# A change to a kernel

A Trainium2 kernel in Tile. Each change is traced through the code before it is run; then its result is given, and at the end why.

## The inputs

From the reference program:

~~~python
D_MODEL = 2048
BATCH = 1
SEQ = 512
DEPTH = 1
D_SSM = D_MODEL
SSM_HEAD_DIM = 64
N_SSM_HEADS = D_SSM // SSM_HEAD_DIM
SSM_GROUPS = 4
D_STATE = 128
CONV_WIDTH = 4
CONV_PAD = (2, 1)
CHUNK = 128
D_XBC = D_SSM + 2 * SSM_GROUPS * D_STATE
N_ATTN_HEADS = D_MODEL // 128
QK_NOPE_DIM = 128
QK_ROPE_DIM = 64
V_HEAD_DIM = 128
D_ATTN = N_ATTN_HEADS * V_HEAD_DIM
Q_LORA = 3 * D_MODEL // 8
KV_LORA = D_MODEL // 4
Q_BLOCK = 128
ROPE_THETA = 10000.0
EPS = 1e-6
D_IN = D_SSM + D_XBC + 2 * N_SSM_HEADS + Q_LORA + KV_LORA + QK_ROPE_DIM + D_ATTN + 2 * D_MODEL
kernel_name = "bidir_hybrid_ssd_mla_gated_merge"
_drawn_inputs = setup_inputs
def setup_inputs(seed: int = 0) -> dict:
    key = jax.random.key(seed)
    ks = jax.random.split(key, 24)
    f32 = jnp.float32
    def nrm(k, shape, fan_in):
        return jax.random.normal(k, shape, f32) * (fan_in ** -0.5)
    def gain(k, shape):
        return 1.0 + 0.02 * jax.random.normal(k, shape, f32)
    def a_log(k):
        return jnp.log(jax.random.uniform(k, (DEPTH, N_SSM_HEADS), f32, minval=1.0, maxval=16.0))
    def dt_bias(k):
        lo, hi = math.log(0.001), math.log(0.1)
        dt = jnp.exp(jax.random.uniform(k, (DEPTH, N_SSM_HEADS), f32) * (hi - lo) + lo)
        return dt + jnp.log(-jnp.expm1(-dt))
    x = jax.random.normal(ks[0], (BATCH, SEQ, D_MODEL), f32)
    offsets = jax.random.randint(ks[1], (BATCH, 1), 0, 4096, dtype=jnp.int32)
    positions = (jnp.arange(SEQ, dtype=jnp.int32)[None, :] + offsets).astype(jnp.int32)
    return {
        "x": x,
        "positions": positions,
        "norm_w": gain(ks[2], (DEPTH, D_MODEL)),
        "w_in": nrm(ks[3], (DEPTH, D_MODEL, D_IN), D_MODEL),
        "conv_w": nrm(ks[4], (DEPTH, CONV_WIDTH, D_XBC), CONV_WIDTH),
        "conv_b": 0.02 * jax.random.normal(ks[5], (DEPTH, D_XBC), f32),
        "a_log_fwd": a_log(ks[6]),
        "a_log_bwd": a_log(ks[7]),
        "dt_bias_fwd": dt_bias(ks[8]),
        "dt_bias_bwd": dt_bias(ks[9]),
        "d_skip": gain(ks[10], (DEPTH, N_SSM_HEADS)),
        "ssm_norm_w": gain(ks[11], (DEPTH, D_SSM)),
        "q_norm_w": gain(ks[12], (DEPTH, Q_LORA)),
        "w_uq": nrm(ks[13], (DEPTH, Q_LORA, N_ATTN_HEADS * (QK_NOPE_DIM + QK_ROPE_DIM)), Q_LORA),
        "kv_norm_w": gain(ks[14], (DEPTH, KV_LORA)),
        "w_ukv": nrm(ks[15], (DEPTH, KV_LORA, N_ATTN_HEADS * (QK_NOPE_DIM + V_HEAD_DIM)), KV_LORA),
        "w_proj_ssm": nrm(ks[16], (DEPTH, D_SSM, D_MODEL), D_SSM),
        "w_proj_attn": nrm(ks[17], (DEPTH, D_ATTN, D_MODEL), D_ATTN),
        "w_out": nrm(ks[18], (DEPTH, D_MODEL, D_MODEL), D_MODEL),
        "final_norm_w": gain(ks[19], (D_MODEL,)),
    }
def setup_inputs(seed=0):
    import zlib
    import numpy as np
    out = dict(_drawn_inputs(seed))
    spreads = {}
    factors = {'norm_w': 3.88,
     'conv_b': 29.896,
     'd_skip': 64.0,
     'ssm_norm_w': 49.088,
     'q_norm_w': 8.0,
     'w_uq': 2.819,
     'kv_norm_w': 8.0,
     'final_norm_w': 8.487}
    for name, (base, spread) in spreads.items():
        noise = np.random.default_rng([zlib.crc32(name.encode()), seed]).standard_normal(out[name].shape)
        drawn = base * np.exp(spread * noise) if base else spread * noise
        out[name] = __import__('jax').numpy.asarray(drawn.astype(out[name].dtype))
    for name, factor in factors.items():
        out[name] = (out[name] * factor).astype(out[name].dtype)
    return out
~~~

## The kernel

This version passes the check below.

~~~python
import math
from collections import deque
import numpy as np
import concourse.bacc as bacc
import concourse.bass as bass
import concourse.tile as tile
from concourse import mybir
from concourse.bass_utils import run_bass_kernel_spmd
F32 = mybir.dt.float32
F32R = mybir.dt.float32r
I32 = mybir.dt.int32
AF = mybir.ActivationFunctionType
ALU = mybir.AluOpType
AX = mybir.AxisListType
P = 128
D = 2048
SEQ = 512
KT = D // P
TT = SEQ // P
GROUPS = 4
HPG = 8
NH = 32
CW = 4
QL = 768
KL = 512
AH = 16
SCALE = 1.0 / math.sqrt(192.0)
EPS = 1e-6
C_SSM, C_XBC, C_DT, C_QA, C_KVA, C_KR, C_ZA, C_GS, C_GA = 0, 2048, 5120, 5184, 5952, 6464, 6528, 8576, 10624
T_DT = 0
T_XBC = 1
T_Z = T_XBC + 24
T_QA = T_Z + 16
T_KVA = T_QA + 6
T_ZA = T_KVA + 4
T_GS = T_ZA + 16
T_GA = T_GS + 16
N_TILES = T_GA + 16
V_NORM, V_CW, V_CB, V_SN, V_QN, V_KN, V_DTB, V_ALOG = 0, 16, 112, 136, 152, 158, 162, 163
N_VEC = 164
K_ID, K_ONE, K_LE, K_GE, K_GT, K_LT, K_INV = 0, 128, 256, 384, 512, 640, 768
N_CST = 769
TWO_PI = 2.0 * math.pi
def _split_const(v, bits):
    parts, rest = [], v
    for b in bits:
        e = math.floor(math.log2(abs(rest)))
        q = 2.0 ** (e - b + 1)
        part = math.floor(rest / q) * q
        parts.append(part)
        rest -= part
    parts.append(float(np.float32(rest)))
    return parts
PI_PARTS = _split_const(TWO_PI, (11, 11))
MAGIC = 1.5 * 2.0 ** 23
class Ctx:
    pass
def build(tc, a):
    nc = tc.nc
    act, dve, pool, pe = nc.scalar, nc.vector, nc.gpsimd, nc.tensor
    opened = {}
    def open_pool(name, bufs=1, side="left", **kw):
        cm = tc.tile_pool(name=name, bufs=bufs, side=side, **kw)
        p = cm.__enter__()
        opened[name] = cm
        return p
    def close_pool(name):
        opened.pop(name).__exit__(None, None, None)
    manual = tc.manual_schedule(engines={mybir.EngineType.PE})
    manual.__enter__()
    cm_ps = tc.tile_pool(name="ps", bufs=1, space=bass.MemoryType.PSUM)
    ps = cm_ps.__enter__()
    cm_dr = tc.tile_pool(name="dr", bufs=1, space=bass.MemoryType.DRAM)
    dr = cm_dr.__enter__()
    gp = open_pool("gp")
    wp = open_pool("wp")
    zs_d = [dr.tile([P, SEQ], F32, name=f"zs_d{i}") for i in range(16)]
    gs_d = [dr.tile([P, SEQ], F32, name=f"gs_d{i}") for i in range(16)]
    ga_d = [dr.tile([P, SEQ], F32, name=f"ga_d{i}") for i in range(16)]
    y_d = [dr.tile([P, SEQ], F32, name=f"y_d{i}") for i in range(16)]
    o_d = [dr.tile([P, SEQ], F32, name=f"o_d{i}") for i in range(16)]
    cst = gp.tile([P, N_CST], F32, name="cst")
    vec = gp.tile([P, N_VEC], F32, name="vec")
    act.dma_start(cst, a["cst"])
    act.dma_start(vec, a["vec"])
    ident = cst[:, K_ID:K_ID + P]
    ones = cst[:, K_ONE:K_ONE + P]
    m_le = cst[:, K_LE:K_LE + P]
    m_ge = cst[:, K_GE:K_GE + P]
    m_gt = cst[:, K_GT:K_GT + P]
    m_lt = cst[:, K_LT:K_LT + P]
    def mm(n="mm"):
        return ps.tile([P, SEQ], F32, tag="mm", bufs=3, name=n)
    def pa(n="pa"):
        return ps.tile([P, SEQ], F32, tag="pa", bufs=2, name=n)
    def pb(n="pb"):
        return ps.tile([P, SEQ], F32, tag="pb", bufs=2, name=n)
    def pc(n="pc"):
        return ps.tile([P, SEQ], F32, tag="pc", bufs=1, name=n)
    def wchunk(src, n, eng=None):
        raw = wp.tile([P, 1024], F32, tag="wraw", bufs=3, name="wraw")[:, :n]
        nc.sync.dma_start(raw, src)
        h = wp.tile([P, 1024], F32R, tag="wh", bufs=3, name="wh")[:, :n]
        l = wp.tile([P, 1024], F32R, tag="wl", bufs=3, name="wl")[:, :n]
        act.copy(h, raw)
        (eng or dve).tensor_sub(l, raw, h.bitcast(F32))
        return h, l
    def mm3(out, wh, wl, xh, xl, start, stop):
        pe.matmul(out, wh, xh, start=start, stop=False)
        pe.matmul(out, wh, xl, start=False, stop=False)
        pe.matmul(out, wl, xh, start=False, stop=stop)
    def gemm(out, chunks, xh, xl):
        total = sum(c[2] for c in chunks)
        for src, k0, nk in chunks:
            h, l = wchunk(src, nk * P)
            for k in range(nk):
                mm3(out, h[:, k * P:(k + 1) * P], l[:, k * P:(k + 1) * P],
                    xh[:, k0 + k, :], xl[:, k0 + k, :], k0 + k == 0, k0 + k == total - 1)
        return out
    def small_rsqrt(v, n, new):
        t = new("rt")
        act.activation(t, v, AF.Sqrt)
        r = new("rr")
        dve.reciprocal(r, t)
        dve.tensor_mul(t, r, r)
        dve.tensor_mul(t, t, v)
        dve.tensor_scalar(t, t, -0.5, 1.5, ALU.mult, ALU.add)
        dve.tensor_mul(r, r, t)
        return r
    hp = open_pool("hp", side="right")
    h_h = hp.tile([P, KT, SEQ], F32R, name="h_h")
    h_l = hp.tile([P, KT, SEQ], F32R, name="h_l")
    xp = open_pool("xp", side="right")
    xs_t = []
    for t in range(TT):
        xt = xp.tile([P, D], F32, name=f"xt{t}")
        nc.sync.dma_start(xt, a["x"][t * P:(t + 1) * P, :])
        scr = xp.tile([P, D], F32, tag="scr", bufs=1, name="scr")
        ss = xp.tile([P, 1], F32, name=f"ss{t}")
        act.activation(scr, xt, AF.Square, accum_out=ss)
        v = xp.tile([P, 1], F32, name=f"v{t}")
        dve.tensor_scalar(v, ss, 1.0 / D, EPS, ALU.mult, ALU.add)
        r = small_rsqrt(v, 1, lambda n: xp.tile([P, 1], F32, name=f"x{n}{t}"))
        dve.tensor_scalar_mul(xt, xt, r)
        xs_t.append(xt)
    for k in range(KT):
        tp = pb()
        for t in range(TT):
            pe.transpose(tp[:, t * P:(t + 1) * P], xs_t[t][:, k * P:(k + 1) * P], ident)
        nw = vec[:, V_NORM + k:V_NORM + k + 1]
        act.activation(h_h[:, k, :], tp, AF.Copy, scale=nw)
        dve.scalar_tensor_tensor(h_l[:, k, :], tp, nw, h_h[:, k, :].bitcast(F32), ALU.mult, ALU.subtract)
    close_pool("xp")
    def win(tile_i):
        return [(a["wi"][tile_i, 0], 0, 8), (a["wi"][tile_i, 1], 8, 8)]
    def in_gemm(tile_i, n="mm"):
        return gemm(mm(n), win(tile_i), h_h, h_l)
    sp = open_pool("sp", reuse_waits="tile")
    krp = open_pool("krp", side="right", reuse_waits="tile")
    kraw = krp.tile([P, SEQ], F32, name="kraw")
    dtp = in_gemm(T_DT, "dtp")
    kr_d = dr.tile([64, SEQ], F32, name="kr_d")
    act.copy(kraw[64:128, :], dtp[64:128, :])
    act.dma_start(kr_d, kraw[64:128, :])
    close_pool("krp")
    mgt_r = sp.tile([P, P], F32R, name="mgt_r")
    mlt_r = sp.tile([P, P], F32R, name="mlt_r")
    act.copy(mgt_r, m_gt)
    act.copy(mlt_r, m_lt)
    dsk = sp.tile([P, NH], F32, name="dsk")
    act.dma_start(dsk, a["dsk"].broadcast_to([P, NH]))
    dtT = sp.tile([P, TT, 64], F32, name="dtT")
    daT = sp.tile([P, TT, 64], F32, name="daT")
    da_h = sp.tile([P, TT, 64], F32R, name="da_h")
    da_l = sp.tile([P, TT, 64], F32R, name="da_l")
    ex = sp.tile([P, 2, 2, TT, NH], F32, name="ex")
    wst = sp.tile([P, 2, TT, NH], F32, name="wst")
    dec = sp.tile([P, TT, 64], F32, name="dec")
    dq = open_pool("dq", side="right", reuse_waits="tile")
    H2 = 64
    v = dq.tile([H2, SEQ], F32, name="v")
    act.activation(v, dtp[0:H2, :], AF.Identity, bias=vec[0:H2, V_DTB:V_DTB + 1])
    e = dq.tile([H2, SEQ], F32, name="e")
    dve.scalar_tensor_tensor(e, v, -1.0, v, ALU.mult, ALU.min)
    act.activation(e, e, AF.Exp)
    an = dq.tile([H2, 1], F32, name="an")
    act.activation(an, vec[0:H2, V_ALOG:V_ALOG + 1], AF.Exp)
    d2 = dq.tile([H2, SEQ], F32, name="d2")
    dve.tensor_scalar(d2, e, 2.0, None, ALU.add)
    rc = dq.tile([H2, SEQ], F32, name="rc")
    dve.reciprocal(rc, d2)
    dve.tensor_mul(e, e, rc)
    u = dq.tile([H2, SEQ], F32, name="u")
    dve.tensor_mul(u, e, e)
    pl = dq.tile([H2, SEQ], F32, name="pl")
    dve.tensor_scalar_mul(pl, u, 1.0 / 19.0)
    for c in (17, 15, 13, 11, 9, 7, 5, 3):
        dve.scalar_tensor_tensor(pl, pl, 1.0 / c, u, ALU.add, ALU.mult)
    dve.scalar_tensor_tensor(pl, pl, 1.0, e, ALU.add, ALU.mult)
    dve.tensor_scalar_max(v, v, 0.0)
    dt64 = dq.tile([P, SEQ], F32, name="dt64")
    dve.scalar_tensor_tensor(dt64[0:H2, :], pl, 2.0, v, ALU.mult, ALU.add)
    da64 = dq.tile([H2, SEQ], F32, name="da64")
    dve.tensor_scalar(da64, dt64[0:H2, :], an, -1.0, ALU.mult, ALU.mult)
    act.copy(dt64[H2:P, :], da64)
    tp = pb()
    for c in range(TT):
        pe.transpose(tp[:, c * P:(c + 1) * P], dt64[:, c * P:(c + 1) * P], ident)
    tpv = tp.rearrange("p (c k) -> p c k", c=TT)
    act.copy(dtT, tpv[:, :, 0:64])
    act.copy(daT, tpv[:, :, 64:128])
    act.copy(da_h, daT)
    dve.tensor_sub(da_l, daT, da_h.bitcast(F32))
    sm = pa()
    smv = sm.rearrange("p (k d c h) -> p k d c h", k=2, d=2, c=TT)
    for kk, dd, mask in ((0, 0, m_le), (0, 1, m_ge), (1, 0, m_gt), (1, 1, m_lt)):
        pe.matmul(smv[:, kk, dd], mask, daT[:, :, dd * NH:(dd + 1) * NH], start=True, stop=True)
    act.activation(ex.rearrange("p k d c h -> p (k d c h)"), sm, AF.Exp)
    tot = pb()
    pe.matmul(tot[:, 0:256], ones, daT.rearrange("p c h -> p (c h)"), start=True, stop=True)
    act.activation(dec.rearrange("p c h -> p (c h)"), tot[:, 0:256], AF.Exp)
    for dd in range(2):
        dve.tensor_mul(wst[:, dd], ex[:, 1, dd], dtT[:, :, dd * NH:(dd + 1) * NH])
    close_pool("dq")
    def r_sum(sq, n, new):
        rp = pc("rp")
        pe.matmul(rp, ones, sq, start=True, stop=True)
        vv = new("vv")
        dve.tensor_scalar(vv, rp, 1.0 / n, EPS, ALU.mult, ALU.add)
        return small_rsqrt(vv, SEQ, new)
    class Fill:
        def __init__(self):
            self.q = deque()
            self.done = set()
        def add(self, key, gen):
            self.q.append((key, gen))
        def step(self):
            key, gen = self.q[0]
            try:
                return next(gen)
            except StopIteration:
                self.q.popleft()
                self.done.add(key)
                return 0
        def run(self, n):
            while n > 0 and self.q:
                n -= self.step()
        def until(self, key):
            while key not in self.done:
                self.step()
        def all(self):
            while self.q:
                self.step()
    def gemm_steps(out, chunks, xh, xl):
        total = sum(c[2] for c in chunks)
        for src, k0, nk in chunks:
            h, l = wchunk(src, nk * P)
            for k in range(nk):
                mm3(out, h[:, k * P:(k + 1) * P], l[:, k * P:(k + 1) * P],
                    xh[:, k0 + k, :], xl[:, k0 + k, :], k0 + k == 0, k0 + k == total - 1)
                yield 3
    fill = Fill()
    def gate_gen(tile_i, fn, dst):
        p_ = mm("gp")
        yield from gemm_steps(p_, win(tile_i), h_h, h_l)
        g_ = gp.tile([P, SEQ], F32, tag="st", bufs=3, name="gate")
        act.activation(g_, p_, fn)
        act.dma_start(dst, g_)
    gates = deque()
    for t0, fn, dst in ((T_ZA, AF.Silu, zs_d), (T_GS, AF.Sigmoid, gs_d), (T_GA, AF.Sigmoid, ga_d)):
        for i in range(16):
            gates.append((t0 + i, fn, dst[i]))
    sw = open_pool("sw", reuse_waits="tile")
    def tmp2(name, n=SEQ):
        return sw.tile([P, SEQ], F32, tag="t", bufs=9, name=name)
    def conv_silu(pst, ch, o):
        w = lambda k: vec[:, V_CW + ch * CW + k:V_CW + ch * CW + k + 1]
        acc = tmp2("cacc")
        act.activation(acc, pst, AF.Identity, bias=vec[:, V_CB + ch:V_CB + ch + 1], scale=w(2))
        dve.scalar_tensor_tensor(acc[:, 2:SEQ], pst[:, 0:SEQ - 2], w(0), acc[:, 2:SEQ], ALU.mult, ALU.add)
        dve.scalar_tensor_tensor(acc[:, 1:SEQ], pst[:, 0:SEQ - 1], w(1), acc[:, 1:SEQ], ALU.mult, ALU.add)
        dve.scalar_tensor_tensor(acc[:, 0:SEQ - 1], pst[:, 1:SEQ], w(3), acc[:, 0:SEQ - 1], ALU.mult, ALU.add)
        act.activation(o, acc, AF.Silu)
        return o
    def bc_heads(t, n):
        return t.unsqueeze(2).broadcast_to([P, t.shape[1], n])
    def flat(t):
        return t.rearrange("p h k -> p (h k)")
    def heads8(t):
        return t.rearrange("p (h k) -> p h k", h=HPG)
    def z_gen(g, ct, zs):
        p_ = mm("zp")
        yield from gemm_steps(p_, win(T_Z + 4 * g + ct), h_h, h_l)
        act.activation(zs[:, ct, :], p_, AF.Silu)
    pending = []
    def ssd_group(g):
        hs = slice(g * HPG, (g + 1) * HPG)
        BT = sw.tile([P, SEQ], F32, tag="BT", name="BT")
        CT = sw.tile([P, SEQ], F32, tag="CT", name="CT")
        b_h = sw.tile([P, TT, P], F32R, tag="b_h", name="b_h")
        b_l = sw.tile([P, TT, P], F32R, tag="b_l", name="b_l")
        c_h = sw.tile([P, SEQ], F32R, tag="c_h", name="c_h")
        c_l = sw.tile([P, SEQ], F32R, tag="c_l", name="c_l")
        xT = sw.tile([P, TT, SEQ], F32, tag="xT", name="xT")
        xTh = xT.rearrange("p c (h k) -> p c h k", h=HPG)
        def transposed(src):
            tp = pb()
            for c in range(TT):
                pe.transpose(tp[:, c * P:(c + 1) * P], src[:, c * P:(c + 1) * P], ident)
            return tp
        def post_b():
            tp = transposed(BT)
            act.copy(flat(b_h), tp)
            dve.tensor_sub(flat(b_l), tp, flat(b_h).bitcast(F32))
        def post_x(ct, xs):
            def f():
                tp = transposed(xs)
                act.copy(xT[:, :, ct * P:(ct + 1) * P], tp.rearrange("p (c k) -> p c k", c=TT))
            return f
        conv_silu(in_gemm(T_XBC + 6 * g + 4), 16 + g, BT)
        while pending:
            pending.pop(0)()
        conv_silu(in_gemm(T_XBC + 6 * g + 5), 20 + g, CT)
        post_b()
        act.copy(c_h, CT)
        pool.tensor_sub(c_l, CT, c_h.bitcast(F32))
        prev = None
        for ct in range(4):
            xs = conv_silu(in_gemm(T_XBC + 6 * g + ct), 4 * g + ct, tmp2("xs"))
            if prev:
                prev()
            prev = post_x(ct, xs)
        zs = sw.tile([P, 4, SEQ], F32, tag="zs", name="zs")
        for ct in range(4):
            fill.add(("z", g, ct), z_gen(g, ct, zs))
        for _ in range(12):
            fill.add("gate", gate_gen(*gates.popleft()))
        left = [16 * 48, 17]
        def gap():
            n = left[0] // left[1]
            left[0] -= n
            left[1] -= 1
            fill.run(n)
        gap()
        prev()
        yo = sw.tile([P, TT, SEQ], F32, tag="yo", name="yo")
        yoh = yo.rearrange("p c (h k) -> p c h k", h=HPG)
        S = [None, None]
        def state_in(dd, c):
            xw = tmp2("xw")
            pool.tensor_mul(heads8(xw), xTh[:, c], bc_heads(wst[:, dd, c, hs], 64))
            xw_h = sw.tile([P, SEQ], F32R, tag="r", bufs=6, name="xw_h")
            xw_l = sw.tile([P, SEQ], F32R, tag="r", bufs=6, name="xw_l")
            act.copy(xw_h, xw)
            dve.tensor_sub(xw_l, xw, xw_h.bitcast(F32))
            return xw_h, xw_l
        def state(dd, c, xw):
            loc = pa("loc")
            mm3(loc, b_h[:, c, :], b_l[:, c, :], xw[0], xw[1], True, True)
            if S[dd] is None:
                S[dd] = sw.tile([P, HPG, 64], F32, tag=f"S{dd}", name=f"S{dd}")
                dve.tensor_copy(flat(S[dd]), loc)
            else:
                s_ = S[dd]
                dve.tensor_mul(s_, s_, bc_heads(dec[:, c, dd * NH + g * HPG:dd * NH + (g + 1) * HPG], 64))
                dve.tensor_add(flat(s_), flat(s_), loc)
            s_h = sw.tile([P, SEQ], F32R, tag="r", bufs=6, name="s_h")
            s_l = sw.tile([P, SEQ], F32R, tag="r", bufs=6, name="s_l")
            act.copy(s_h, flat(S[dd]))
            dve.tensor_sub(s_l, flat(S[dd]), s_h.bitcast(F32))
            return s_h, s_l
        def offdiag(dd, c, s_):
            off = pa("off")
            cs = slice(c * P, (c + 1) * P)
            mm3(off, c_h[:, cs], c_l[:, cs], s_[0], s_[1], True, True)
            tmp = tmp2("tmp")
            dve.tensor_mul(heads8(tmp), heads8(off), bc_heads(ex[:, 0, dd, c, hs], 64))
            pool.tensor_add(yo[:, c], yo[:, c], tmp)
        nxt = [state_in(0, 0), state_in(1, 3)]
        for c in range(TT):
            pool.tensor_mul(yoh[:, c], xTh[:, c], bc_heads(dsk[:, hs], 64))
        for i in range(3):
            ss = [state(0, i, nxt[0]), state(1, 3 - i, nxt[1])]
            if i < 2:
                nxt = [state_in(0, i + 1), state_in(1, 2 - i)]
            gap()
            offdiag(0, i + 1, ss[0])
            offdiag(1, 2 - i, ss[1])
            gap()
        cbs, ybs = {}, {}
        def cb_make(c):
            cs = slice(c * P, (c + 1) * P)
            cb = pb("cb")
            pe.matmul(cb[:, 0:P], BT[:, cs], CT[:, cs], start=True, stop=True)
            cbf = sw.tile([P, P], F32, tag="cbf", bufs=2, name="cbf")
            cbb = sw.tile([P, P], F32, tag="cbb", bufs=2, name="cbb")
            dve.tensor_mul(cbf, cb[:, 0:P], m_le)
            dve.tensor_mul(cbb, cb[:, 0:P], m_ge)
            cbs[c] = (cbf, cbb)
        def seg_make(c, q):
            h0 = g * HPG + q * 4
            seg = pa("seg")
            i = 0
            for dd, stat, mask in ((0, mgt_r, m_le), (1, mlt_r, m_ge)):
                for src in (da_h, da_l):
                    mv = sw.tile([P, 4, P], F32R, tag=f"mv{i}", name=f"mv{i}")
                    pool.tensor_mul(mv, bc_heads(src[:, c, dd * NH + h0:dd * NH + h0 + 4].bitcast(F32), P),
                                    mask.unsqueeze(1).broadcast_to([P, 4, P]))
                    pe.matmul(seg, stat, flat(mv), start=(i == 0), stop=(i == 3))
                    i += 1
            E = sw.tile([P, 4, P], F32, tag="E", bufs=2, name="E")
            act.activation(flat(E), seg, AF.Exp)
            G = sw.tile([P, 4, P], F32, tag="G", bufs=2, name="G")
            G2 = tmp2("G2").rearrange("p (h l) -> p h l", h=4)
            cbf, cbb = cbs[c]
            dve.tensor_mul(G, bc_heads(dtT[:, c, h0:h0 + 4], P), cbf.unsqueeze(1).broadcast_to([P, 4, P]))
            dve.tensor_mul(G2, bc_heads(dtT[:, c, NH + h0:NH + h0 + 4], P), cbb.unsqueeze(1).broadcast_to([P, 4, P]))
            dve.tensor_add(G, G, G2)
            dve.tensor_mul(G, G, E)
            return G
        def diag(c, q, G):
            if q == 0:
                ybs[c] = pc("yb")
            yb = ybs[c]
            for j in range(4):
                hh = q * 4 + j
                ct, half = hh // 2, hh % 2
                pe.matmul(yb[half * 64:(half + 1) * 64, ct * P:(ct + 1) * P],
                          xT[:, c, hh * 64:(hh + 1) * 64], G[:, j, :], start=True, stop=False)
                if half == 1:
                    pe.matmul(yb[:, ct * P:(ct + 1) * P], yo[:, c, ct * P:(ct + 1) * P], ident,
                              start=False, stop=True)
            if q == 1:
                cs = slice(c * P, (c + 1) * P)
                dve.tensor_mul(zs[:, :, cs], zs[:, :, cs], yb.rearrange("p (t l) -> p t l", t=4))
        last = None
        for c in range(TT):
            cb_make(c)
            for q in range(2):
                G = seg_make(c, q)
                gap()
                if last:
                    if last[0] == 0 and last[1] == 1:
                        for ct in range(4):
                            fill.until(("z", g, ct))
                    diag(*last)
                last = (c, q, G)
        gap()
        gap()
        diag(*last)
        sq = tmp2("sq")
        act.activation(sq, zs[:, 0, :], AF.Square)
        for ct in range(1, 4):
            sq2 = tmp2("sq2")
            act.activation(sq2, zs[:, ct, :], AF.Square)
            dve.tensor_add(sq, sq, sq2)
        def norm():
            R = r_sum(sq, 512, tmp2)
            for ct in range(4):
                t = 4 * g + ct
                yn = gp.tile([P, SEQ], F32, tag="st", bufs=3, name="yn")
                dve.scalar_tensor_tensor(yn, zs[:, ct, :], vec[:, V_SN + t:V_SN + t + 1], R, ALU.mult, ALU.mult)
                act.dma_start(y_d[t], yn)
        pending.append(norm)
    for g in range(GROUPS):
        ssd_group(g)
    fill.run(30)
    pending.pop(0)()
    close_pool("sw")
    close_pool("sp")
    ap = open_pool("ap", reuse_waits="tile")
    aw = open_pool("aw", reuse_waits="tile")
    cq_h = ap.tile([P, 6, SEQ], F32R, name="cq_h")
    cq_l = ap.tile([P, 6, SEQ], F32R, name="cq_l")
    ckv_h = ap.tile([P, 4, SEQ], F32R, name="ckv_h")
    ckv_l = ap.tile([P, 4, SEQ], F32R, name="ckv_l")
    cosT = ap.tile([P, SEQ], F32, name="cosT")
    sinT = ap.tile([P, SEQ], F32, name="sinT")
    kra = ap.tile([P, SEQ], F32R, name="kra")
    krb = ap.tile([P, SEQ], F32R, name="krb")
    def awt(name):
        return aw.tile([P, SEQ], F32, tag="t", bufs=6, name=name)
    def compress(t0, n, tag):
        raw = aw.tile([P, n, SEQ], F32, name=tag + "raw")
        sqs = aw.tile([P, SEQ], F32, name=tag + "sqs")
        for i in range(n):
            p_ = in_gemm(t0 + i)
            while pending:
                pending.pop(0)()
            act.copy(raw[:, i, :], p_)
            if i == 0:
                act.activation(sqs, raw[:, i, :], AF.Square)
            else:
                sq_i = awt("sqi")
                act.activation(sq_i, raw[:, i, :], AF.Square)
                dve.tensor_add(sqs, sqs, sq_i)
        return raw, sqs
    def compressed(raw, sqs, n, vcol, xh, xl):
        R = r_sum(sqs, n * P, awt)
        for i in range(n):
            w = vec[:, vcol + i:vcol + i + 1]
            dve.scalar_tensor_tensor(raw[:, i, :], raw[:, i, :], w, R, ALU.mult, ALU.mult)
            act.copy(xh[:, i, :], raw[:, i, :])
            dve.tensor_sub(xl[:, i, :], raw[:, i, :], xh[:, i, :].bitcast(F32))
    raw_q, sqs_q = compress(T_QA, 6, "q")
    pending.append(lambda: compressed(raw_q, sqs_q, 6, V_QN, cq_h, cq_l))
    raw_kv, sqs_kv = compress(T_KVA, 4, "kv")
    fill.run(24)
    compressed(raw_kv, sqs_kv, 4, V_KN, ckv_h, ckv_l)
    posi = aw.tile([P, SEQ], I32, tag="a", bufs=6, name="posi")
    act.dma_start(posi, a["pos"].broadcast_to([P, SEQ]))
    ang, ang2, nn, nh_, nl_ = (aw.tile([P, SEQ], F32, tag="a", bufs=6, name=n) for n in ("ang", "ang2", "nn", "nh_", "nl_"))
    dve.tensor_copy(ang, posi)
    dve.tensor_scalar_mul(ang, ang, cst[:, K_INV:K_INV + 1])
    dve.tensor_scalar(nn, ang, 1.0 / TWO_PI, MAGIC, ALU.mult, ALU.add)
    dve.tensor_scalar(nn, nn, -MAGIC, None, ALU.add)
    dve.tensor_scalar(nh_, nn, 2.0 ** -11, MAGIC, ALU.mult, ALU.add)
    dve.tensor_scalar(nh_, nh_, -MAGIC, 2.0 ** 11, ALU.add, ALU.mult)
    dve.tensor_sub(nl_, nn, nh_)
    c1, c2, c3 = PI_PARTS
    for q_, c_ in ((nh_, c1), (nl_, c1), (nh_, c2), (nl_, c2), (nn, c3)):
        dve.scalar_tensor_tensor(ang, q_, -c_, ang, ALU.mult, ALU.add)
    def wrap(t):
        dve.tensor_scalar(nn, t, math.pi, -TWO_PI, ALU.is_gt, ALU.mult)
        dve.tensor_add(t, t, nn)
        dve.tensor_scalar(nn, t, -math.pi, TWO_PI, ALU.is_lt, ALU.mult)
        dve.tensor_add(t, t, nn)
        lim = float(np.nextafter(np.float32(math.pi), np.float32(0)))
        dve.tensor_scalar(t, t, lim, -lim, ALU.min, ALU.max)
    dve.tensor_scalar(ang2, ang, math.pi / 2, None, ALU.add)
    wrap(ang)
    act.activation(sinT, ang, AF.Sin)
    wrap(ang2)
    act.activation(cosT, ang2, AF.Sin)
    k1, k2, o1, o2, kt = (aw.tile([P, SEQ], F32, tag="a", bufs=6, name=n) for n in ("k1", "k2", "o1", "o2", "kt"))
    for qd in range(4):
        act.dma_start(k1[qd * 32:(qd + 1) * 32, :], kr_d[0:32, :])
        act.dma_start(k2[qd * 32:(qd + 1) * 32, :], kr_d[32:64, :])
    dve.tensor_mul(o1, k1, cosT)
    dve.tensor_mul(kt, k2, sinT)
    dve.tensor_sub(o1, o1, kt)
    dve.tensor_mul(o2, k2, cosT)
    dve.tensor_mul(kt, k1, sinT)
    dve.tensor_add(o2, o2, kt)
    for qd in range(4):
        r_ = slice(qd * 32, (qd + 1) * 32)
        act.copy(kra[r_, :], (o1, o2)[qd % 2][r_, :])
    pool.memset(krb.bitcast(F32), 0.0)
    for qd in range(2):
        r_ = slice(qd * 32, (qd + 1) * 32)
        dve.tensor_sub(krb[r_, :], (o1, o2)[qd][r_, :], kra[r_, :].bitcast(F32))
    fill.all()
    close_pool("aw")
    close_pool("hp")
    at = open_pool("at", side="right", reuse_waits="tile")
    qrs, vs, qks = {}, {}, {}
    def at_t(name):
        return at.tile([P, SEQ], F32, tag="t", bufs=8, name=name)
    def rope_gen(hg):
        t1 = mm("t1")
        yield from gemm_steps(t1, [(a["wur"][hg, 0], 0, 6)], cq_h, cq_l)
        q1, qb = at_t("q1"), at_t("qb")
        dve.tensor_mul(q1, t1, cosT)
        dve.tensor_mul(qb, t1, sinT)
        yield None
        t2 = mm("t2")
        yield from gemm_steps(t2, [(a["wur"][hg, 1], 0, 6)], cq_h, cq_l)
        q2, qa = at_t("q2"), at_t("qa")
        dve.tensor_mul(qa, t2, sinT)
        dve.tensor_mul(q2, t2, cosT)
        dve.tensor_sub(q1, q1, qa)
        dve.tensor_add(q2, q2, qb)
        qr = at.tile([P, 4, SEQ], F32R, tag="qr", name="qr")
        for j, s_ in enumerate((q1, q2)):
            act.copy(qr[:, j, :], s_)
            dve.tensor_sub(qr[:, 2 + j, :], s_, qr[:, j, :].bitcast(F32))
        qrs[hg] = qr
        yield None
    def v_gen(hg):
        v_h = at.tile([P, TT, SEQ], F32R, tag="v_h", bufs=2, name="v_h")
        v_l = at.tile([P, TT, SEQ], F32R, tag="v_l", bufs=2, name="v_l")
        vs[hg] = (v_h, v_l)
        for i in range(2):
            wh, wl = wchunk(a["wv"][hg, i], 1024)
            for t2 in range(2):
                vp = mm("vp")
                for t in (2 * t2, 2 * t2 + 1):
                    o = vp[:, (t % 2) * 256:(t % 2 + 1) * 256]
                    tk = slice(t * P, (t + 1) * P)
                    for k in range(4):
                        s_ = slice(k * 256, (k + 1) * 256)
                        pe.matmul(o, ckv_h[:, k, tk], wh[:, s_], start=(k == 0), stop=False)
                        pe.matmul(o, ckv_h[:, k, tk], wl[:, s_], start=False, stop=False)
                        pe.matmul(o, ckv_l[:, k, tk], wh[:, s_], start=False, stop=(k == 3))
                        yield 1.5
                vv = vp.rearrange("p (t c) -> p t c", t=2)
                sl = (slice(None), slice(2 * t2, 2 * t2 + 2), slice(i * 256, (i + 1) * 256))
                act.copy(v_h[sl], vv)
                dve.tensor_sub(v_l[sl], vv, v_h[sl].bitcast(F32))
            yield None
    def qk_gen(hd):
        qp = mm("qp")
        yield from gemm_steps(qp, [(a["wun"][hd], 0, 6)], cq_h, cq_l)
        qh, ql, kh, kl = (at.tile([P, SEQ], F32R, tag=n, bufs=2, name=n) for n in ("qh", "ql", "kh", "kl"))
        act.copy(qh, qp)
        dve.tensor_sub(ql, qp, qh.bitcast(F32))
        kp = mm("kp")
        yield from gemm_steps(kp, [(a["wk"][hd], 0, 4)], ckv_h, ckv_l)
        act.copy(kh, kp)
        dve.tensor_sub(kl, kp, kh.bitcast(F32))
        stack = at.tile([P, SEQ], F32R, tag="stack", bufs=2, name="stack")
        j = hd % 4
        for i in range(4):
            nc.sync.dma_start(stack[i * 32:(i + 1) * 32, :].bitcast(F32),
                              qrs[hd // 4][j * 32:(j + 1) * 32, i, :].bitcast(F32))
        zt = at.tile([P, SEQ], F32, tag="zt", bufs=2, name="zt")
        nc.sync.dma_start(zt, zs_d[hd])
        qks[hd] = (qh, ql, kh, kl, stack, zt)
    def chain(*gens):
        for g_ in gens:
            yield from g_
    def part(gen):
        for n in gen:
            if n is None:
                return
            yield n
    rv = chain(rope_gen(0), v_gen(0))
    for i in range(4):
        fill.add("rv", part(rv))
    fill.add(("qk", 0), qk_gen(0))
    for hd in range(1, AH):
        fill.add(("qk", hd), qk_gen(hd))
        if hd % 4 == 1 and hd < 12:
            rv = chain(rope_gen(hd // 4 + 1), v_gen(hd // 4 + 1))
        if hd < 12 and hd % 4:
            for _ in range(2 if hd % 4 == 3 else 1):
                fill.add(("rv", hd), part(rv))
    fill.until(("qk", 0))
    fill.run(15)
    heads = {}
    def scores(hd, t):
        qh, ql, kh, kl, stack, zt = qks[hd]
        tk = slice(t * P, (t + 1) * P)
        s = pa("s")
        pe.matmul(s, qh[:, tk], kh, start=True, stop=False)
        pe.matmul(s, qh[:, tk], kl, start=False, stop=False)
        pe.matmul(s, ql[:, tk], kh, start=False, stop=False)
        pe.matmul(s, stack[:, tk], kra, start=False, stop=False)
        pe.matmul(s, stack[:, tk], krb, start=False, stop=True)
        mx, nm, sm_, rs = (at.tile([P, 1], F32, tag=n, bufs=4, name=n) for n in ("mx", "nm", "sm_", "rs"))
        dve.tensor_reduce(mx, s, AX.X, ALU.max)
        dve.tensor_scalar_mul(nm, mx, -SCALE)
        pr = at_t("pr")
        act.activation(pr, s, AF.Exp, bias=nm, scale=SCALE, accum_out=sm_)
        dve.reciprocal(rs, sm_)
        dve.tensor_scalar_mul(pr, pr, rs)
        heads[hd][2][t] = pr
    def trans(hd, t):
        tk = slice(t * P, (t + 1) * P)
        pt_h, pt_l, prs = heads[hd]
        tp = pb()
        for k in range(TT):
            pe.transpose(tp[:, k * P:(k + 1) * P], prs[t][:, k * P:(k + 1) * P], ident)
        tpv = tp.rearrange("p (k l) -> p k l", k=TT)
        act.copy(pt_h[:, :, tk], tpv)
        dve.tensor_sub(pt_l[:, :, tk], tpv, pt_h[:, :, tk].bitcast(F32))
    def pv(hd):
        pt_h, pt_l, _ = heads.pop(hd)
        v_h, v_l = vs[hd // 4]
        zt = qks.pop(hd)[5]
        op = pc("op")
        for k in range(TT):
            dv = slice((hd % 4) * P, (hd % 4 + 1) * P)
            mm3(op, v_h[:, k, dv], v_l[:, k, dv], pt_h[:, k, :], pt_l[:, k, :], k == 0, k == TT - 1)
        og = at_t("og")
        dve.tensor_mul(og, op, zt)
        act.dma_start(o_d[hd], og)
    for hd in range(AH):
        pt_h = at.tile([P, TT, SEQ], F32R, tag="pt_h", bufs=2, name="pt_h")
        pt_l = at.tile([P, TT, SEQ], F32R, tag="pt_l", bufs=2, name="pt_l")
        heads[hd] = (pt_h, pt_l, {})
        fill.until(("qk", hd))
        scores(hd, 0)
        if hd:
            trans(hd - 1, 3)
        fill.run(9)
        scores(hd, 1)
        fill.run(9)
        if hd:
            pv(hd - 1)
        trans(hd, 0)
        scores(hd, 2)
        fill.run(9)
        trans(hd, 1)
        fill.run(6)
        scores(hd, 3)
        fill.run(9)
        trans(hd, 2)
        fill.run(9)
    fill.all()
    trans(AH - 1, 3)
    pv(AH - 1)
    close_pool("at")
    close_pool("ap")
    fy = open_pool("fy", reuse_waits="tile")
    fp = open_pool("fp", side="right", reuse_waits="tile")
    def ytile(dt, n):
        return fy.tile([P, SEQ], dt, tag="y", bufs=32, name=n)
    def otile(dt, n):
        return fp.tile([P, SEQ], dt, tag="o", bufs=48, name=n)
    def load_split(dram, i, n, new):
        st = gp.tile([P, SEQ], F32, tag="st", bufs=3, name=n + "st")
        nc.sync.dma_start(st, dram)
        h, l = new(F32R, n + "h"), new(F32R, n + "l")
        act.copy(h, st)
        (dve if i % 2 else pool).tensor_sub(l, st, h.bitcast(F32))
        return h, l
    def proj(out, w, n, xs_):
        for hf in range(2):
            h, l = wchunk(a[w][n, hf], 1024)
            for k in range(8):
                xh, xl = xs_[hf * 8 + k]
                mm3(out, h[:, k * P:(k + 1) * P], l[:, k * P:(k + 1) * P], xh, xl,
                    hf == 0 and k == 0, hf == 1 and k == 7)
        return out
    ys = [load_split(y_d[i], i, f"y{i}", ytile) for i in range(16)]
    ms = []
    os_ = []
    for n in range(16):
        p_ = proj(mm("ps_"), "wps", n, ys)
        gt = gp.tile([P, SEQ], F32, tag="st", bufs=3, name="gt")
        nc.sync.dma_start(gt, gs_d[n])
        m_ = otile(F32, f"ms{n}")
        dve.tensor_mul(m_, p_, gt)
        ms.append(m_)
        if n >= 2:
            os_.append(load_split(o_d[n - 2], n, f"o{n - 2}", otile))
    for i in (14, 15):
        os_.append(load_split(o_d[i], i, f"o{i}", otile))
    mg = []
    for n in range(16):
        p_ = proj(mm("pa_"), "wpa", n, os_)
        gt = gp.tile([P, SEQ], F32, tag="st", bufs=3, name="gt")
        nc.sync.dma_start(gt, ga_d[n])
        dve.tensor_mul(gt, p_, gt)
        dve.tensor_add(ms[n], ms[n], gt)
        mh, ml = ytile(F32R, f"mh{n}"), ytile(F32R, f"ml{n}")
        act.copy(mh, ms[n])
        dve.tensor_sub(ml, ms[n], mh.bitcast(F32))
        mg.append((mh, ml))
    fw = []
    for cg in range(4):
        fw.append(otile(F32, f"fw{cg}"))
        act.dma_start(fw[cg], a["fnw"][:, cg * SEQ:(cg + 1) * SEQ].broadcast_to([P, SEQ]))
    xo = [[None] * 4 for _ in range(TT)]
    ssf = gp.tile([P, TT, 4], F32, name="ssf")
    def out_cols(cg, ts, accs):
        for t in ts:
            xo[t][cg] = otile(F32, f"xo{t}_{cg}")
            act.dma_start(xo[t][cg], a["x"][t * P:(t + 1) * P, cg * SEQ:(cg + 1) * SEQ])
        for kc in range(8):
            h, l = wchunk(a["wo"][cg, kc], 1024)
            for k in range(2):
                kk = kc * 2 + k
                mh, ml = mg[kk]
                s_ = slice(k * SEQ, (k + 1) * SEQ)
                for t, acc in zip(ts, accs):
                    tk = slice(t * P, (t + 1) * P)
                    pe.matmul(acc, mh[:, tk], h[:, s_], start=(kk == 0), stop=False)
                    pe.matmul(acc, mh[:, tk], l[:, s_], start=False, stop=False)
                    pe.matmul(acc, ml[:, tk], h[:, s_], start=False, stop=(kk == KT - 1))
        for t, acc in zip(ts, accs):
            dve.tensor_add(xo[t][cg], xo[t][cg], acc)
            scr = gp.tile([P, SEQ], F32, tag="st", bufs=3, name="scr")
            act.activation(scr, xo[t][cg], AF.Square, accum_out=ssf[:, t, cg:cg + 1])
    def finish(t):
        v = gp.tile([P, 1], F32, name=f"fv{t}")
        dve.tensor_reduce(v, ssf[:, t, :], AX.X, ALU.add)
        dve.tensor_scalar(v, v, 1.0 / D, EPS, ALU.mult, ALU.add)
        r = small_rsqrt(v, 1, lambda n: gp.tile([P, 1], F32, name=f"{n}{t}"))
        for cg in range(4):
            if cg % 2:
                dve.scalar_tensor_tensor(xo[t][cg], xo[t][cg], r, fw[cg], ALU.mult, ALU.mult)
            else:
                act.activation(xo[t][cg], xo[t][cg], AF.Copy, scale=r)
                pool.tensor_mul(xo[t][cg], xo[t][cg], fw[cg])
            nc.sync.dma_start(a["out"][t * P:(t + 1) * P, cg * SEQ:(cg + 1) * SEQ], xo[t][cg])
    out_cols(0, range(4), [pa("f"), pa("f"), pb("f"), pb("f")])
    out_cols(1, range(4), [mm("f"), mm("f"), mm("f"), pc("f")])
    out_cols(2, range(4), [pa("f"), pa("f"), pb("f"), pb("f")])
    out_cols(3, (0, 1), [mm("f"), mm("f")])
    for t in (0, 1):
        finish(t)
    out_cols(3, (2, 3), [mm("f"), pc("f")])
    for t in (2, 3):
        finish(t)
    manual.__exit__(None, None, None)
    close_pool("fy")
    close_pool("fp")
    close_pool("wp")
    close_pool("gp")
    cm_dr.__exit__(None, None, None)
    cm_ps.__exit__(None, None, None)
def layout(inp):
    c = np.ascontiguousarray
    w = inp["w_in"][0]
    cols = [np.arange(C_DT, C_DT + 64), np.arange(C_KR, C_KR + 64)]
    for g in range(GROUPS):
        cols.append(np.arange(C_XBC + g * 512, C_XBC + (g + 1) * 512))
        cols.append(np.arange(C_XBC + D + g * P, C_XBC + D + (g + 1) * P))
        cols.append(np.arange(C_XBC + D + 512 + g * P, C_XBC + D + 512 + (g + 1) * P))
    cols.append(np.arange(C_SSM, C_SSM + D))
    cols.append(np.arange(C_QA, C_QA + QL))
    cols.append(np.arange(C_KVA, C_KVA + KL))
    for c0 in (C_ZA, C_GS, C_GA):
        cols.append(np.arange(c0, c0 + D))
    w = w[:, np.concatenate(cols)]
    wi = c(w.reshape(2, 8, P, N_TILES, P).transpose(3, 0, 2, 1, 4))
    uq = inp["w_uq"][0].reshape(6, P, AH, 192)
    wun = c(uq[:, :, :, :P].transpose(2, 1, 0, 3))
    ur = uq[:, :, :, P:].reshape(6, P, 4, 4, 2, 32)
    wur = c(ur.transpose(2, 4, 1, 0, 3, 5).reshape(4, 2, P, 6, P))
    ukv = inp["w_ukv"][0].reshape(4, P, AH, 256)
    wk = c(ukv[:, :, :, :P].transpose(2, 1, 0, 3))
    wv = c(ukv[:, :, :, P:].reshape(4, P, 4, 2, 256).transpose(2, 3, 1, 0, 4))
    sq = lambda m: c(m.reshape(2, 8, P, KT, P).transpose(3, 0, 2, 1, 4))
    wo = c(inp["w_out"][0].reshape(8, 2, P, 4, 512).transpose(3, 0, 2, 1, 4))
    f = np.float32
    col = lambda v: v.reshape(-1, P).T
    z64 = np.zeros(64, f)
    vec = np.concatenate([
        col(inp["norm_w"][0]),
        inp["conv_w"][0].reshape(CW, 24, P).transpose(2, 1, 0).reshape(P, 96),
        col(inp["conv_b"][0]), col(inp["ssm_norm_w"][0]), col(inp["q_norm_w"][0]), col(inp["kv_norm_w"][0]),
        np.concatenate([inp["dt_bias_fwd"][0], inp["dt_bias_bwd"][0], z64])[:, None],
        np.concatenate([inp["a_log_fwd"][0], inp["a_log_bwd"][0], z64])[:, None]], axis=1)
    i = np.arange(P)
    inv = (f(1.0) / np.power(10000.0, np.arange(0, 64, 2) / 64).astype(f)).astype(f)
    cst = np.concatenate([
        np.eye(P, dtype=f), np.ones((P, P), f), (i[:, None] <= i).astype(f), (i[:, None] >= i).astype(f),
        (i[:, None] > i).astype(f), (i[:, None] < i).astype(f), np.tile(inv, 4)[:, None]], axis=1)
    two = lambda m: m.reshape(m.shape[0], m.shape[1], P, -1)
    return {
        "x": c(inp["x"][0]), "pos": c(inp["positions"]), "wi": two(wi), "wun": wun.reshape(AH, P, -1),
        "wur": two(wur), "wk": wk.reshape(AH, P, -1), "wv": two(wv), "wps": two(sq(inp["w_proj_ssm"][0])),
        "wpa": two(sq(inp["w_proj_attn"][0])), "wo": two(wo), "vec": c(vec), "cst": c(cst),
        "dsk": c(inp["d_skip"]), "fnw": c(inp["final_norm_w"][None, :])}
def kernel(**inputs):
    arrays = layout({k: np.asarray(v) for k, v in inputs.items()})
    nc = bacc.Bacc("TRN2", target_bir_lowering=False, num_devices=1)
    aps = {k: nc.dram_tensor(k, v.shape, mybir.dt.from_np(v.dtype), kind="ExternalInput").ap()
           for k, v in arrays.items()}
    aps["out"] = nc.dram_tensor("out_0_dram", (SEQ, D), F32, kind="ExternalOutput").ap()
    with tile.TileContext(nc) as tc:
        build(tc, aps)
    r = run_bass_kernel_spmd(nc, [arrays], core_ids=[0])
    return r.results[0]["out_0_dram"].reshape(1, SEQ, D)
~~~

## The check

Each version is built for the chip and then run in the instruction-level simulator with its race detector on. The run must end, and the outputs must be finite and agree with the reference within bounds. A version can fail by a data race, a semaphore race, a deadlock, NaN or inf, wrong values, a read of memory that it has not written, or a refusal by the build. The simulator fills memory that was never written with NaN and refuses most reads of bytes that still belong to an earlier tile. Tile gives a tile its slot at its first write; tiles of one tag take their slots in the order in which the code first writes them, while other ready work may be reordered; a deadlock over slots is found when the kernel is built. The race detector takes semaphore waits and drains, with what follows from them, as order. Queue order serves between TensorE's matmuls and transposes, except in the row-tile case below; on another engine it does not order a compute instruction's write after an earlier compute instruction's read, whatever the distance. It also counts as data races, when nothing orders them, two engines on one PSUM bank and 32-partition quadrant, reads included; two matmuls from different row tiles of one tiling mode into one bank and quadrant; and two Pool instructions in which different Q7 cores both read or both write the same 16 partitions, the cores being counted from each operand's start partition. A wait on an engine's compute instruction covers its earlier compute instructions. Most reads of SBUF or PSUM bytes last written under another tensor's name are refused, padding included.

## Change 1, to the kernel above

~~~diff
--- before.py
+++ after.py
@@ -134,22 +134,30 @@
     xs_t = []
     for t in range(TT):
         xt = xp.tile([P, D], F32, name=f"xt{t}")
-        nc.sync.dma_start(xt, a["x"][t * P:(t + 1) * P, :])
-        scr = xp.tile([P, D], F32, tag="scr", bufs=1, name="scr")
-        ss = xp.tile([P, 1], F32, name=f"ss{t}")
-        act.activation(scr, xt, AF.Square, accum_out=ss)
+        ss = xp.tile([P, 2], F32, name=f"ss{t}")
+        for i in range(2):
+            cs = slice(i * D // 2, (i + 1) * D // 2)
+            nc.sync.dma_start(xt[:, cs], a["x"][t * P:(t + 1) * P, cs])
+            scr = xp.tile([P, D // 2], F32, tag="scr", bufs=1, name="scr")
+            act.activation(scr, xt[:, cs], AF.Square, accum_out=ss[:, i:i + 1])
         v = xp.tile([P, 1], F32, name=f"v{t}")
-        dve.tensor_scalar(v, ss, 1.0 / D, EPS, ALU.mult, ALU.add)
+        dve.tensor_add(v, ss[:, 0:1], ss[:, 1:2])
+        dve.tensor_scalar(v, v, 1.0 / D, EPS, ALU.mult, ALU.add)
         r = small_rsqrt(v, 1, lambda n: xp.tile([P, 1], F32, name=f"x{n}{t}"))
-        dve.tensor_scalar_mul(xt, xt, r)
+        for i in range(2):
+            cs = slice(i * D // 2, (i + 1) * D // 2)
+            dve.tensor_scalar_mul(xt[:, cs], xt[:, cs], r)
         xs_t.append(xt)
-    for k in range(KT):
-        tp = pb()
+    for k0 in (0, 8):
+        tps = [mm(), mm(), mm(), pa(), pa(), pb(), pb(), pc()]
         for t in range(TT):
-            pe.transpose(tp[:, t * P:(t + 1) * P], xs_t[t][:, k * P:(k + 1) * P], ident)
-        nw = vec[:, V_NORM + k:V_NORM + k + 1]
-        act.activation(h_h[:, k, :], tp, AF.Copy, scale=nw)
-        dve.scalar_tensor_tensor(h_l[:, k, :], tp, nw, h_h[:, k, :].bitcast(F32), ALU.mult, ALU.subtract)
+            for k in range(8):
+                pe.transpose(tps[k][:, t * P:(t + 1) * P], xs_t[t][:, (k0 + k) * P:(k0 + k + 1) * P], ident)
+        for k in range(8):
+            nw = vec[:, V_NORM + k0 + k:V_NORM + k0 + k + 1]
+            act.activation(h_h[:, k0 + k, :], tps[k], AF.Copy, scale=nw)
+            dve.scalar_tensor_tensor(h_l[:, k0 + k, :], tps[k], nw, h_h[:, k0 + k, :].bitcast(F32),
+                                     ALU.mult, ALU.subtract)
     close_pool("xp")
     def win(tile_i):
         return [(a["wi"][tile_i, 0], 0, 8), (a["wi"][tile_i, 1], 8, 8)]
@@ -198,30 +206,31 @@
         dve.scalar_tensor_tensor(pl, pl, 1.0 / c, u, ALU.add, ALU.mult)
     dve.scalar_tensor_tensor(pl, pl, 1.0, e, ALU.add, ALU.mult)
     dve.tensor_scalar_max(v, v, 0.0)
-    dt64 = dq.tile([P, SEQ], F32, name="dt64")
+    dt64 = gp.tile([P, SEQ], F32, tag="st", bufs=3, name="dt64")
     dve.scalar_tensor_tensor(dt64[0:H2, :], pl, 2.0, v, ALU.mult, ALU.add)
     da64 = dq.tile([H2, SEQ], F32, name="da64")
     dve.tensor_scalar(da64, dt64[0:H2, :], an, -1.0, ALU.mult, ALU.mult)
     act.copy(dt64[H2:P, :], da64)
-    tp = pb()
-    for c in range(TT):
-        pe.transpose(tp[:, c * P:(c + 1) * P], dt64[:, c * P:(c + 1) * P], ident)
-    tpv = tp.rearrange("p (c k) -> p c k", c=TT)
-    act.copy(dtT, tpv[:, :, 0:64])
-    act.copy(daT, tpv[:, :, 64:128])
-    act.copy(da_h, daT)
-    dve.tensor_sub(da_l, daT, da_h.bitcast(F32))
-    sm = pa()
-    smv = sm.rearrange("p (k d c h) -> p k d c h", k=2, d=2, c=TT)
-    for kk, dd, mask in ((0, 0, m_le), (0, 1, m_ge), (1, 0, m_gt), (1, 1, m_lt)):
-        pe.matmul(smv[:, kk, dd], mask, daT[:, :, dd * NH:(dd + 1) * NH], start=True, stop=True)
-    act.activation(ex.rearrange("p k d c h -> p (k d c h)"), sm, AF.Exp)
-    tot = pb()
-    pe.matmul(tot[:, 0:256], ones, daT.rearrange("p c h -> p (c h)"), start=True, stop=True)
-    act.activation(dec.rearrange("p c h -> p (c h)"), tot[:, 0:256], AF.Exp)
-    for dd in range(2):
-        dve.tensor_mul(wst[:, dd], ex[:, 1, dd], dtT[:, :, dd * NH:(dd + 1) * NH])
     close_pool("dq")
+    def dt_post():
+        tp = pb()
+        for c in range(TT):
+            pe.transpose(tp[:, c * P:(c + 1) * P], dt64[:, c * P:(c + 1) * P], ident)
+        tpv = tp.rearrange("p (c k) -> p c k", c=TT)
+        act.copy(dtT, tpv[:, :, 0:64])
+        act.copy(daT, tpv[:, :, 64:128])
+        act.copy(da_h, daT)
+        dve.tensor_sub(da_l, daT, da_h.bitcast(F32))
+        sm = pa()
+        smv = sm.rearrange("p (k d c h) -> p k d c h", k=2, d=2, c=TT)
+        for kk, dd, mask in ((0, 0, m_le), (0, 1, m_ge), (1, 0, m_gt), (1, 1, m_lt)):
+            pe.matmul(smv[:, kk, dd], mask, daT[:, :, dd * NH:(dd + 1) * NH], start=True, stop=True)
+        act.activation(ex.rearrange("p k d c h -> p (k d c h)"), sm, AF.Exp)
+        tot = pb()
+        pe.matmul(tot[:, 0:256], ones, daT.rearrange("p c h -> p (c h)"), start=True, stop=True)
+        act.activation(dec.rearrange("p c h -> p (c h)"), tot[:, 0:256], AF.Exp)
+        for dd in range(2):
+            dve.tensor_mul(wst[:, dd], ex[:, 1, dd], dtT[:, :, dd * NH:(dd + 1) * NH])
     def r_sum(sq, n, new):
         rp = pc("rp")
         pe.matmul(rp, ones, sq, start=True, stop=True)
@@ -318,7 +327,7 @@
                 act.copy(xT[:, :, ct * P:(ct + 1) * P], tp.rearrange("p (c k) -> p c k", c=TT))
             return f
         conv_silu(in_gemm(T_XBC + 6 * g + 4), 16 + g, BT)
-        while pending:
+        if g:
             pending.pop(0)()
         conv_silu(in_gemm(T_XBC + 6 * g + 5), 20 + g, CT)
         post_b()
@@ -330,12 +339,14 @@
             if prev:
                 prev()
             prev = post_x(ct, xs)
+            if g == 0 and ct == 1:
+                dt_post()
         zs = sw.tile([P, 4, SEQ], F32, tag="zs", name="zs")
         for ct in range(4):
             fill.add(("z", g, ct), z_gen(g, ct, zs))
-        for _ in range(12):
+        for _ in range(11):
             fill.add("gate", gate_gen(*gates.popleft()))
-        left = [16 * 48, 17]
+        left = [15 * 48, 18]
         def gap():
             n = left[0] // left[1]
             left[0] -= n
@@ -343,6 +354,7 @@
             fill.run(n)
         gap()
         prev()
+        gap()
         yo = sw.tile([P, TT, SEQ], F32, tag="yo", name="yo")
         yoh = yo.rearrange("p c (h k) -> p c h k", h=HPG)
         S = [None, None]
@@ -464,7 +476,9 @@
         pending.append(norm)
     for g in range(GROUPS):
         ssd_group(g)
-    fill.run(30)
+    for gt in gates:
+        fill.add("gate", gate_gen(*gt))
+    fill.run(36)
     pending.pop(0)()
     close_pool("sw")
     close_pool("sp")
~~~

### Trace

1. The diff, hunk by hunk.
 - Input norm: each `xt` loads, squares and scales in two halves. `ss` becomes [P, 2] and `scr` [P, 1024] (tag "scr", bufs=1).
 - Input transposes: two rounds of eight PSUM tiles, `[mm(), mm(), mm(), pa(), pa(), pb(), pb(), pc()]`.
 - `dt64` moves from `dq` to `gp`, tag "st" (bufs=3). The `dtT`/`daT`/`ex`/`dec`/`wst` work becomes `dt_post()`, and `dq` closes before it.
 - `while pending` becomes `if g`. `dt_post()` is called at g == 0, ct == 1.
 - 11 gates per group, `left = [15 * 48, 18]`, one more `gap()`.
 - After the groups the remaining gates are added, then `fill.run(36)`.

2. Halves. For i=0 `cs` is 0:1024, for i=1 it is 1024:2048. Together the DMAs, squares and scalings cover all of `xt`. Column i of `ss` is written by the `accum_out` of half i, and `dve.tensor_add(v, ss[:, 0:1], ss[:, 1:2])` reads both after they are written. Both inputs start at partition 0, so they share a quadrant. The sum is still divided by D, as the two halves total 2048 elements. `scr` is [P, 1024] F32, matching the half. Values agree with the old form up to rounding.

3. PSUM in the new transposes. Tags mm 3 + pa 2 + pb 2 + pc 1 = 8 banks, exactly the eight banks of 2 KiB. Round k0=0: at t=0 the PE writes columns 0:128 of all eight, and at t=3 columns 384:512. The source is columns `(k0 + k) * P`, up to 15*128:2048 for k0=8, k=7. Is an earlier column block harmed when t interleaves over banks? Transposes overwrite their own columns and nothing accumulates, so a cleared `has_written` bit does not alter data (the Trainium skill, PSUM page, says `first_mm` clears bits, not data). Round k0=8 needs bank 0 back: the ACT copy and DVE subtraction of `tps[0]` depend only on round one's transposes, so the release does not wait on later PE work. No cycle.

4. Are `tps[k]` reads a bank conflict? ACT reads, then DVE reads with `h_h[:, k0 + k, :]` as an input, which is written by that same ACT instruction. That dependency separates the two readers. The next PE write of the bank follows both through the tile's release.

5. `dt64` lifetime. DVE writes partitions 0:64 and `act.copy(dt64[H2:P, :], da64)` writes 64:128, so all 128 are present for the transposes. The other "st" tiles before the final phase are `gate` and `yn`. Up to g=0, ct=1, the fill queue is empty and `norm` has not run, so `dt64` is the only "st" tile then and is released after four transposes. The size equals the tag's 2 KiB slot. Closing `dq` early leaves `da64` with its reader already traced, and later occupants depend on its release.

6. Does anything read the `sp` results before `dt_post()`? Readers are `state_in` (`wst`), `state` (`dec`), `offdiag` (`ex`), `seg_make` (`da_h`, `da_l`, `dtT`), all after the ct loop. `dt_post` runs at ct=1. Its free names (`dt64`, `ident`, `dtT`, `daT`, `da_h`, `da_l`, `ones`, `ex`, `dec`, `wst` and the masks among them) are not rebound in `build`. `tp`, `sm` and `tot` take pb, pa, pb; each is freed by ACT work not depending on later PE instructions. The preceding `prev()` for ct=0 holds a pb only until its copy.

7. Pending. At g=0 the list is empty and nothing is popped. At g=1,2,3 it holds one `norm`, popped before new `zs` writes, as `z_gen` runs only from the first `gap()`. After g=3 one remains, popped before `close_pool("sw")`.

8. Gap counts. 1 before `prev()`, 1 after, 6 in the i loop, 8 in the c/q loop, 2 at the end: 18. The amount is 720/18 = 40 each, and since a step yields 3, each gap executes 14 steps. Seventeen gaps give 238 of 15*16 = 240 steps; the last runs 2 and exhausts the queue, including the trailing ACT and DMA. `z` tiles need 64 steps, done by gap 5, and `fill.until` covers them before the first `zs` product.

9. Gates: 44 popped, 4 left, all added. `fill.run(36)` executes 12 steps of a 16-step generator. In the former version 12 gates + 4 z were drained inside the group: 14 gaps of 15 steps and 3 of 16 cover 256, so its `fill.run(30)` met an empty queue. Now a generator stops at 8 steps of chunk one and 4 of chunk two, holding an mm bank and one slot each of `wh` and `wl`. That is new.

10. Does the held chunk deadlock `compress`? Six q tiles and four kv tiles issue 20 `wchunk` calls before `fill.run(24)` resumes the generator. PE order is manual, so the held `wh` cannot be released before those gemms. If slots rotated strictly, the third later `wh` would need the held slot and stall for ever. The allocator takes slots from a free pool instead: two `wh`, two `wl` and two mm slots keep circulating, `wh` and `wl` released by completed gemms, mm by the ACT copy into `raw` that follows each gemm. The demand closes with two slots.

11. The open accumulation group in the held bank: later matmuls use other mm banks, and the `norm` sum uses pc. `first_mm` clears only its own bank, so the held partial sum survives. `fill.run(24)` runs 8 steps: 4 finish that gate, 4 start the next. No direct `wchunk` follows until `fill.all()`, which precedes `close_pool("hp")`. All `ga_d` tiles are therefore written before the final phase reads them.

12. "st" at that point: gates and four `yn` share three slots, each freed by its outgoing DMA. The loop variable `gt` is consumed immediately by `gate_gen(*gt)`; the later name `gt` does not matter.

13. Weighing. No ordering, coverage or capacity fault follows from the lines. The riskiest new access is the half-run gate generator holding `wh`, `wl` and an mm bank across twenty `wchunk` calls; free-pool slot allocation with two slots left closes it. The forecast is a pass, with a slot deadlock as the residual risk.

Verdict before the run: it passes the check (chance of passing: 85 in 100).

### Result

The version passed the check.

## Why change 1 passed

A near version was refused by the build:

~~~text
ValueError: Not enough space for pool "sw" with 88 kb per partition, max_allocated=0 in MemoryType.SB. There was 72.5625 kb per partition left
  Pool allocated at kernel.py:64
  line 869, in kernel: build(tc, aps)
  line 817, in build: cm_ps.__exit__(None, None, None)
~~~

From that version to this one:

~~~diff
--- before.py
+++ after.py
@@ -207,9 +207,10 @@
     dve.scalar_tensor_tensor(pl, pl, 1.0, e, ALU.add, ALU.mult)
     dve.tensor_scalar_max(v, v, 0.0)
-    dt64 = dq.tile([P, SEQ], F32, name="dt64")
+    dt64 = gp.tile([P, SEQ], F32, tag="st", bufs=3, name="dt64")
     dve.scalar_tensor_tensor(dt64[0:H2, :], pl, 2.0, v, ALU.mult, ALU.add)
     da64 = dq.tile([H2, SEQ], F32, name="da64")
     dve.tensor_scalar(da64, dt64[0:H2, :], an, -1.0, ALU.mult, ALU.mult)
     act.copy(dt64[H2:P, :], da64)
+    close_pool("dq")
     def dt_post():
         tp = pb()
@@ -341,5 +342,4 @@
             if g == 0 and ct == 1:
                 dt_post()
-                close_pool("dq")
         zs = sw.tile([P, 4, SEQ], F32, tag="zs", name="zs")
         for ct in range(4):
~~~

The easiest place to break is SBUF space when `sw` opens. Its tags add up to 88 KiB:
- "t" 18
- `BT`, `CT`, `b_h`, `b_l`, `c_h`, `c_l` 12
- `xT`, `zs`, `yo` 24
- "r" 12
- `S0`, `S1` 4
- `cbf`, `cbb` 2
- `mv0` to `mv3` 8
- `E`, `G` 8

The near version closed `dq` only inside `ssd_group`, after `sw = open_pool("sw", reuse_waits="tile")`. Its `dq` then held eight tiles of 2 KiB (`v`, `e`, `d2`, `rc`, `u`, `pl`, `dt64`, `da64`) and the small `an`, just over 16 KiB. The message gives 88 kb wanted and 72.5625 kb left. Returning those 16 KiB leaves a little over 88.56 KiB, so `sw` fits with about half a KiB to spare.

This version runs `close_pool("dq")` before `sw` opens. `dt_post()`, traced later, reads no tile of `dq`: of that block's work it needs only `dt64`, and `dt64` now stands in `gp`, which stays open. Its tag "st" already has three 2 KiB slots, so it costs no space, and no other "st" tile is written before `dt_post()` has read it. The rule, that pools open together must fit, comes from the message; the sizes come from the code.

On a chip. No chip run of this version is shown, and a pass in the simulator leaves that open.

The trace in hindsight. The forecast was right. Step 5 came nearest: it saw the tag's existing 2 KiB slot and the early close of `dq`, but never asked whether `sw` would fit beside an open `dq`. Step 13's "capacity" clearance therefore rested on no sum of SBUF (step 3 added up only the PSUM banks), although the margin is about half a KiB. Recounted and correct: 18 gaps, 238 of 240 steps, 4 gates left, 12 of 16 steps in `fill.run(36)`, 20 `wchunk` calls. The result settles the open doubt of steps 10 and 13: the half-run gate holding `wh`, `wl` and an mm bank causes no slot deadlock. The build bears out step 10's free-pool reading for this case.

To carry over. When work is deferred past the opening of a large pool, check whether its source tile keeps an earlier pool open at that moment, and add up the open pools in bytes. If the tile moves to another pool's tag, check that tag's slot size and its other users up to the last read.
